# A change to a kernel

A Trainium2 kernel in Tile. Each change is traced through the code before it is run; then its result is given, and at the end why.

## The inputs

From the reference program:

~~~python
D_MODEL = 1024
BATCH = 1
SEQ = 1024
DEPTH = 1
CHUNK = 64
SUB = 16
N_SUB = CHUNK // SUB
EPS = 1e-6
A_HEADS = 8
A_DK = 128
A_KEY = A_HEADS * A_DK
A_DV = D_MODEL // A_HEADS
B_HEADS = 4
B_KEY = D_MODEL // 2
B_DK = B_KEY // B_HEADS
B_DV = D_MODEL // B_HEADS
B_RANK = 16
B_GATE_NORM = 16.0
C_HEADS = 8
C_DK = 128
C_KEY = C_HEADS * C_DK
C_DV = D_MODEL // C_HEADS
C_CONV = 4
C_QKV = 2 * C_KEY + D_MODEL
D_FF = 4 * D_MODEL
N_BRANCH = 3
SPLITS = (A_KEY, A_KEY, D_MODEL, D_MODEL,
          B_KEY, B_KEY, D_MODEL, B_RANK, D_MODEL,
          C_QKV, C_HEADS, C_HEADS, D_MODEL,
          N_BRANCH * D_MODEL)
N_IN = 2 * A_KEY + 2 * D_MODEL + 2 * B_KEY + 2 * D_MODEL + B_RANK + C_QKV + 2 * C_HEADS + D_MODEL + N_BRANCH * D_MODEL
kernel_name = 'hybrid_hgrn2_gla_gdn_encoder'
_first_inputs = setup_inputs
_narrow_inputs = setup_inputs
~~~

The reference program's inputs, by name, type and shape:

~~~text
x: float32 [1, 1024, 1024]
ln_mix_pre: float32 [1, 1024]
ln_mix_post: float32 [1, 1024]
ln_mlp_pre: float32 [1, 1024]
ln_mlp_post: float32 [1, 1024]
w_in: float32 [1, 1024, 14368]
hgrn_lb_logits: float32 [1, 1024]
gla_w_gk: float32 [1, 16, 512]
gla_b_gk: float32 [1, 512]
gdn_conv: float32 [1, 4, 3072]
gdn_a_log: float32 [1, 8]
gdn_dt_bias: float32 [1, 8]
hgrn_onorm: float32 [1, 128]
gla_onorm: float32 [1, 256]
gdn_onorm: float32 [1, 128]
w_out: float32 [1, 1024, 1024]
w_up: float32 [1, 1024, 4096]
w_down: float32 [1, 4096, 1024]
~~~

## The kernel

This version passes the check below. Parts that the changes do not touch are left out, as marked.

~~~python
from contextlib import ExitStack
import numpy as np
import concourse.bass as bass
import concourse.tile as tile
from concourse import mybir
from concourse._compat import with_exitstack
F32 = mybir.dt.float32
F32R = mybir.dt.float32r
I32 = mybir.dt.int32
AF = mybir.ActivationFunctionType
ALU = mybir.AluOpType
AX = mybir.AxisListType
PSUM = bass.MemoryType.PSUM
DRAM = bass.MemoryType.DRAM
P = 128
T = 1024
D = 1024
NK = 8
# ... lines 19 to 24 stand in the diff
OFF = {}
_o = 0
for _n, _w in (("aq", 1024), ("af", 1024), ("av", 1024), ("ag", 1024), ("bq", 512), ("bk", 512), ("bv", 1024),
               ("gk", 16), ("bg", 1024), ("cq", 1024), ("ck", 1024), ("cv", 1024), ("ca", 8), ("cb", 8),
               ("cg", 1024), ("am", 1024), ("bm", 1024), ("cm", 1024)):
    OFF[_n] = _o
    _o += _w
def _cols(name, start, n):
# ... lines 33 to 37 left out
for _g in range(4):
    if _g:
        W256["VA", _g] = [_cols("av", 256 * _g, 256)]
    W256["VB", _g] = [_cols("bv", 256 * _g, 256)]
    W256["B", _g] = [_cols("bq", 128 * _g, 128), _cols("bk", 128 * _g, 128)]
    for _j in range(2):
        _h = 2 * _g + _j
        W128["A", _h] = [_cols("aq", 128 * _h, 128)]
        W256["C", _h] = [_cols("cq", 128 * _h, 128), _cols("cv", 128 * _h, 128)]
        for _b in "abc":
            W256["G" + _b, _h] = [_cols(_b + "g", 128 * _h, 128), _cols(_b + "m", 128 * _h, 128)]
I256 = {k: i for i, k in enumerate(W256)}
I128 = {k: i for i, k in enumerate(W128)}
def layout(inputs):
# ... lines 52 to 58 left out
    def percol(v):
        return np.ascontiguousarray(v.reshape(-1, P).T)
# ... lines 61 to 63 left out
    masks = np.zeros((P, 6, 64), np.float32)
    masks[:, 0] = i[:, None] == 2 * np.arange(64)[None]
    masks[:, 1] = i[:, None] // 2 == np.arange(64)[None]
    for n, h in enumerate(LEVELS[2:]):
        blk = np.arange(64)[None] // h
        masks[:, 2 + n] = (i[:, None] // (2 * h) == blk) & (i[:, None] % (2 * h) < h)
# ... lines 70 to 75 left out
    return {
        "x": f["x"].reshape(T, D),
# ... lines 78 to 89 left out
        "conv": np.ascontiguousarray(f["gdn_conv"][0].reshape(4, 24, P).transpose(2, 1, 0)),
        "alog": rows(f["gdn_a_log"][0]),
        "dtb": rows(f["gdn_dt_bias"][0]),
        "masks": masks,
        "consts": consts,
    }
class Pipe:
    def __init__(self, ctx, tc, a, out):
        self.tc, self.nc, self.a, self.out = tc, tc.nc, a, out
        pool = lambda name, bufs=1, **k: ctx.enter_context(tc.tile_pool(name=name, bufs=bufs, **k))
        self.const = pool("const")
        self.hold = ExitStack()
        self.hp = self.hold.enter_context(tc.tile_pool(name="h", bufs=1, side="right"))
        self.dram = pool("scratch", space=DRAM)
        self.psum = ctx.enter_context(ExitStack())
        self.banks = ExitStack()
        self.pj = self.banks.enter_context(tc.tile_pool(name="pj", bufs=5, space=PSUM))
        self.mx = self.banks.enter_context(tc.tile_pool(name="mx", bufs=3, space=PSUM))
# ... lines 108 to 110 left out
    def name(self, s):
        self.n += 1
        return f"{s}_{self.n}"
    def scratch(self, s, shape):
        return self.dram.tile(list(shape), F32, name=self.name(s))
    def bank(self, s="mx"):
        return self.mx.tile([P, 512], F32, name=self.name(s), tag="mx")
    def pbank(self):
        return self.pj.tile([P, 512], F32, name=self.name("pj"), tag="pj")
    def m(self, s):
        return self.mp.tile([P, SLOT], F32, name=self.name(s), tag="m")
    def c(self, s):
# ... lines 123 to 130 stand in the diff
        return self.nc.scalar.copy(hi, raw), self.nc.vector.tensor_tensor(lo, raw, hi, ALU.subtract)
    def load_w(self, src, nk, width, late=None):
        with self.tc.high_priority(offset=self.ahead):
            return self._load_w(src, nk, width, late)
    def _load_w(self, src, nk, width, late):
        per = 1024 // width
        out = []
        for c in range(0, nk, per):
            m = min(per, nk - c)
# ... lines 140 to 146 stand in the diff
        return out
    def product(self, bank, stat, mov, close=True, opened=False, more=False):
        n = len(stat)
        def mm(x, y, first, last):
            self.nc.tensor.matmul(bank, x, y, start=first and not (opened or more), stop=last and close, skip_group_check=more)
        for k in range(n):
            (sh, sl), (mh, ml) = stat[k], mov[k]
            mm(sh, mh, k == 0, False)
            mm(sh, ml, False, False)
            mm(sl, mh, False, k == n - 1)
    def rsqrt(self, x, n):
# ... lines 158 to 160 left out
        v.tensor_scalar(y.bitcast(I32), y.bitcast(I32), -1.0, float(0x5F3759DF), ALU.mult, ALU.add)
        v.tensor_scalar(x, x, -0.5, None, ALU.mult)
        for i in range(3):
            v.tensor_tensor(t, y, y, ALU.mult)
            v.tensor_tensor(t, t, x, ALU.mult)
            v.scalar_tensor_tensor(x if i == 2 else y, t, 1.5, y, ALU.add, ALU.mult)
    def soon(self):
        return self.tc.high_priority(offset=self.evac)
    def rstd(self, ms, eps):
# ... lines 170 to 172 left out
        v.tensor_scalar(h, ms, eps, -0.5, ALU.add, ALU.mult)
# ... lines 174 to 176 left out
        v.scalar_tensor_tensor(h, t, 1.5, y, ALU.add, ALU.mult)
        return h
def load_consts(p):
# ... lines 180 to 182 left out
    p.ident, p.tri, p.neg, p.ones = (cs[:, i, :] for i in range(4))
# ... lines 184 to 186 left out
def load_more(p):
    nc, c, a = p.nc, p.const, p.a
    mk = c.tile([P, 6, 64], F32, name="mk")
    nc.sync.dma_start(mk, a["masks"])
    p.masks = mk.bitcast(I32)
# ... lines 192 to 195 left out
    p.conv = c.tile([P, 24, 4], F32, name="conv")
    nc.sync.dma_start(p.conv, a["conv"])
    nc.vector.tensor_scalar(p.onorm, p.onorm, 0.5, None, ALU.mult)
def lower_bound(p):
# ... lines 200 to 208 left out
    v.tensor_scalar(om, lb, -1.0, 1.0, ALU.mult, ALU.add)
    p.lb, p.om = lb, om
def stage_in(p):
    nc, v = p.nc, p.nc.vector
    hi = p.hp.tile([P, NK, T], F32R, name="hT_hi", tag="hi")
    lo = p.hp.tile([P, NK, T], F32R, name="hT_lo", tag="lo")
    p.h = (hi, lo)
    def front(t):
        xs = []
        for j in range(2):
            xt = p.stage.tile([P, D], F32, name=p.name("x_in"), tag="x_in", bufs=4)
            with p.tc.high_priority(offset=p.ahead + 100 if t == 0 else 0):
                nc.sync.dma_start(xt, p.a["x"][(t + j) * P:(t + j + 1) * P, :])
            xs.append(xt)
# ... lines 223 to 231 left out
    def back(t, xs):
        dst = slice(t * P, (t + 2) * P)
# ... lines 234 to 250 left out
def h_moving(p, half):
    s = slice(half * 512, half * 512 + 512)
    return [(p.h[0][:, k, s], p.h[1][:, k, s]) for k in range(NK)]
# ... lines 254 to 256 left out
def channel(w, j):
    return [(hi[:, j * P:(j + 1) * P], lo[:, j * P:(j + 1) * P]) for hi, lo in w]
def bc(ap, shape):
    return ap.broadcast_to(list(shape))
def small_part(p):
# ... lines 262 to 265 left out
    for half in range(2):
        b = p.bank("smT")
        for c in range(4):
            nc.tensor.transpose(b[0:16, c * P:(c + 1) * P], p.narrow[:, half * 4 + c, 0:16], p.ident)
        s = p.m("sm")[0:16, :512]
        act.copy(s, b[0:16, :])
        sm.append(s)
# ... lines 273 to 276 left out
    def decay_exp(heads):
        for hd in heads:
            for half in range(2):
                b = p.bank("fb")
                nc.tensor.matmul(b, wgk[:, hd * P:(hd + 1) * P], sm[half], start=True, stop=True)
                x, t = p.e("fbx"), p.m("fbt")[:, :512]
                act.activation(x, b, AF.Identity, bias=p.bgk[:, hd:hd + 1])
                act.activation(t, x, AF.Abs)
                act.activation(t, t, AF.Exp, scale=-1.0)
                fb.append((hd, half, x, t))
# ... lines 287 to 290 left out
    def decay_end():
        for hd, half, x, t in fb:
            act.activation(x, x, AF.Exp, scale=1.0 / 16.0)
            p.fbd[hd, half] = p.scratch("fb", [P, 512])
            nc.scalar.dma_start(p.fbd[hd, half], x)
        fb.clear()
    p.dtd, p.fbd = {}, {}
# ... lines 298 to 302 left out
    v.tensor_tensor(u3, cab[:, :, 0, :].rearrange("p c h -> p h c"), bc(p.dtb.unsqueeze(2), [P, 8, 8]), ALU.add)
    act.activation(t1, u, AF.Abs)
    act.activation(t1, t1, AF.Exp, scale=-1.0)
    decay_exp(range(4))
    act.activation(t1, t1, AF.Ln, bias=1.0)
    v.scalar_tensor_tensor(u, u, 0.0, t1, ALU.max, ALU.add)
    v.tensor_scalar(ea, ea, -1.0, None, ALU.mult)
    v.tensor_tensor(la.rearrange("p (h c) -> p h c", h=8), u3, bc(ea.unsqueeze(2), [P, 8, 8]), ALU.mult)
    decay_log()
    b = p.bank("cum")
# ... lines 313 to 330 left out
    for h in range(8):
        for half in range(2):
            bb = p.e("browb").rearrange("p (c i) -> p c i", c=4)
            r0 = h * 8 + half * 4
            nc.sync.dma_start(bb, p.brow[r0:r0 + 4, :].partition_broadcast(P))
            for c in range(4):
                v.scalar_tensor_tensor(bb[:, c, :], bb[:, c, :], p.bcol[:, r0 + c:r0 + c + 1], p.neg,
                                       ALU.subtract, ALU.add)
            act.activation(bb, bb, AF.Exp)
            d = p.scratch("dt", [P, 4, P])
            nc.scalar.dma_start(d, bb)
# ... lines 342 to 370 stand in the diff
            kb = p.bank("kk")
            for c in range(4):
                kc = ks[:, c * P:(c + 1) * P]
                nc.tensor.matmul(kb[:, c * P:(c + 1) * P], kc, kc, start=True, stop=True)
            dt = p.m("dt_in")[:, :512]
            nc.sync.dma_start(dt.rearrange("p (c i) -> p c i", c=4), p.dtd[h, half])
            nt = p.m("nt")[:, :512]
# ... lines 378 to 384 left out
def solve_part(p):
    nc, v = p.nc, p.nc.vector
    keep = lambda n, s=64: p.const.tile([P, s], F32, name=n)
    def turn(x, dst):
# ... lines 389 to 392 left out
        b = p.bank("turn")
        nc.tensor.matmul(b[:, 0:64], w, p.fold, start=True, stop=True)
        v.tensor_copy(dst, b[:, 0:64])
    p.early.close()
    yp = p.early.enter_context(p.tc.tile_pool(name="solve", bufs=1, reuse_waits="tile"))
# ... lines 398 to 403 left out
    v.tensor_scalar(rows, diag, EPS, None, ALU.add)
# ... lines 405 to 412 left out
    v.tensor_tensor(sv, sv, bc(brows.unsqueeze(1), [P, 64, 64]), ALU.mult)
    yield
    v.tensor_tensor(sv, sv, bc(rows.unsqueeze(2), [P, 64, 64]), ALU.mult)
    v.memset(diag, 1.0)
    yield
    for j in range(1, 63):
        n = 63 - j
        lim = 512 // n
        for c0 in range(0, j, lim):
            m = min(lim, j - c0)
            t3 = yp.tile([P, 512], F32, name=p.name("sv_t"), tag="sv_t", bufs=2)[:, :m * n].rearrange("p (c i) -> p c i", c=m)
            v.tensor_tensor(t3, bc(sv[:, j, j + 1:64].unsqueeze(1), [P, m, n]),
                            bc(sv[:, c0:c0 + m, j:j + 1], [P, m, n]), ALU.mult)
            v.tensor_tensor(sv[:, c0:c0 + m, j + 1:64], sv[:, c0:c0 + m, j + 1:64], t3, ALU.add)
        yield
    p.zsd = p.scratch("zs", [P, 64, 64])
    nc.sync.dma_start(p.zsd, sv)
    p.xsd = p.scratch("xs", [64, 64, 64])
    for i0 in range(0, 64, 8):
        xt = p.m("xt")[0:64, :512].rearrange("p (i j) -> p i j", i=8)
        v.tensor_copy(xt, sv[0:64].rearrange("p j i -> p i j")[:, i0:i0 + 8, :])
        nc.sync.dma_start(p.xsd[:, i0:i0 + 8, :], xt)
# ... lines 435 to 527 stand in the diff
    o = p.m("o")[:, :512]
    act.copy(o.rearrange("p (c i) -> p c i", c=per), ob)
    o3 = o.rearrange("p (c i) -> p c i", c=per)
    for j in range(per):
        junk = p.gp.tile([P, 256], F32, name=p.name("junk"), tag="gt")
        act.activation(junk[:, :dv], o3[:, j, :], AF.Square, accum_out=ss_out[:, c0 + j:c0 + j + 1])
        o_out.append(o3[:, j, :])
def decay_part(p, w, pair):
    nc, act = p.nc, p.nc.scalar
    for j in range(2):
        h = 2 * pair + j
        for half in range(2):
            b = p.pbank()
            p.product(b, channel(w, j), h_moving(p, half))
            f, k = p.m("f")[:, :512], p.m("k")[:, :512]
            with p.soon():
                act.activation(f, b, AF.Sigmoid)
                act.activation(k, b, AF.Sigmoid, scale=-1.0)
            act.activation(f, f, AF.Identity, scale=p.om[:, h:h + 1], bias=p.lb[:, h:h + 1])
            act.activation(k, k, AF.Identity, scale=p.om[:, h:h + 1])
            p.fad[h, half], p.kad[h, half] = p.scratch("fa", [P, 512]), p.scratch("ka", [P, 512])
            nc.scalar.dma_start(p.fad[h, half], f)
            nc.scalar.dma_start(p.kad[h, half], k)
def even(t):
    return t.rearrange("p (i two) -> p i two", two=2)[:, :, 0]
def odd(t):
    return t.rearrange("p (c i two) -> p c i two", c=4, two=2)[:, :, :, 1]
def first64(t):
# ... lines 556 to 592 stand in the diff
        for j in range(2):
            p.product(b[:, j, :], h_stationary(p, t + j), w)
        yield t, b
def first_project(p, w, ready):
    tiles = []
    p.narrow = p.m("narrow")[:, :256].rearrange("p (t n) -> p t n", t=8)
    for t in range(8):
# ... lines 600 to 603 left out
        b = p.pbank()
        p.product(b[:, :288], h_stationary(p, t), w)
        with p.soon():
            p.nc.scalar.copy(vt[:, t % 4, :], b[:, 0:256])
            p.nc.vector.tensor_copy(p.narrow[:, t, :], b[:, 256:288])
        tiles.append(vt[:, t % 4, :])
    return tiles
def v_project(p, w):
    tiles = []
    for t, b in token_pairs(p, w):
        if t % 4 == 0:
            vt = p.w4("v").rearrange("p (t n) -> p t n", t=4)
        with p.soon():
            p.nc.scalar.copy(vt[:, t % 4:t % 4 + 2, :], b)
# ... lines 618 to 634 stand in the diff
    col = lambda t: t[:, r0:r0 + 4]
    three = lambda t: t.rearrange("p (c i) -> p c i", c=4)
    k, dt, xl, eb = (p.c(n) for n in ("k_in", "dt_in", "xl", "eb"))
    z3 = three(p.m("z")[:, :512])
    nc.gpsimd.memset(z3[64:128, :, 0:64], 0.0)
    nc.sync.dma_start(k, p.ksd[h, half])
    nc.sync.dma_start(three(dt), p.dtd[h, half])
# ... lines 642 to 647 left out
    v.tensor_tensor(x3[0:64, 1], x3[0:64, 1], bc(col(p.rk)[0:64].unsqueeze(2), [64, 4, 64]), ALU.mult)
    b = p.bank("VT").rearrange("p (c i) -> p c i", c=4)
    for c in range(4):
        mm(b[64:128, c, 0:64], x3[0:64, 1, c, :], x3[0:64, 0, c, :], start=True, stop=True)
    vt = x3[64:128, 0]
    v.tensor_tensor(vt, b[64:128, :, 0:64], bc(col(p.nrb)[64:128].unsqueeze(2), [64, 4, 64]), ALU.mult)
    b = p.bank("Z12").rearrange("p (c i) -> p c i", c=4)
    for c in range(4):
        mm(b[0:64, c, 0:64], vt[:, c, :], z3[64:128, c, 64:128], start=True, stop=True)
    v.tensor_copy(z3[0:64, :, 64:128], b[0:64, :, 0:64])
    b = p.bank("kTc")
    for c in range(4):
        nc.tensor.transpose(b[:, c * P:(c + 1) * P], k[:, c * P:(c + 1) * P], p.ident)
    kd, vb = p.c("kd"), p.m("vb")[:, :512]
    v.tensor_tensor(three(kd), three(b), bc(col(p.skd).unsqueeze(2), [P, 4, P]), ALU.mult)
    b = p.bank("vTc")
    for c in range(4):
        nc.tensor.transpose(b[:, c * P:(c + 1) * P], vv[:, c * P:(c + 1) * P], p.ident)
    v.tensor_tensor(three(vb), three(b), bc(col(p.beta).unsqueeze(2), [P, 4, P]), ALU.mult)
    at = p.m("atc")[:, :512]
    b = p.bank("kq")
    for c in range(4):
        mm(b[:, c * P:(c + 1) * P], k[:, c * P:(c + 1) * P], q[:, c * P:(c + 1) * P], start=True, stop=True)
    for c in range(4):
        s = slice(c * P, (c + 1) * P)
        v.scalar_tensor_tensor(at[:, s], b[:, s], p.rk[:, r0 + c:r0 + c + 1], dt[:, s], ALU.mult, ALU.mult)
    sq, qd = p.m("sq")[:, :512], p.m("qd")[:, :512]
    act.activation(sq, q, AF.Square)
    b = p.bank("ssq")
    for c in range(4):
        mm(b[:, c:c + 1], sq[:, c * P:(c + 1) * P], p.ones[:, 0:1], start=True, stop=True)
    v.tensor_copy(sq_out, b[:, 0:4])
    v.tensor_tensor(qd, q, eb, ALU.mult)
    ob = p.bank("oc").rearrange("p (c i) -> p c i", c=4)
    vn = p.m("vn")[:, :512]
    for c in range(4):
        s = slice(c * P, (c + 1) * P)
        begun = not (half == 0 and c == 0)
        last = half == 1 and c == 3
        b = p.bank("vS")
        if begun:
            mm(b[:, P:2 * P], k[:, s], st[0][:, :P], start=True, stop=True)
            mm(ob[:, c, :], qd[:, s], st[0][:, :P], start=True, stop=False)
            v.scalar_tensor_tensor(vb[:, s], b[:, P:2 * P], p.skbe[:, r0 + c:r0 + c + 1], vb[:, s], ALU.mult, ALU.add)
        mm(b[:, 0:P], z3[:, c, :], vb[:, s], start=True, stop=True)
        act.copy(vn[:, s], b[:, 0:P])
        if not last:
            b = p.bank("dS")
            mm(b[:, 0:P], kd[:, s], vn[:, s], start=True, stop=True)
        mm(ob[:, c, :], at[:, s], vn[:, s], start=not begun, stop=True)
        if not last:
            new = p.sp.tile([P, 256], F32, name=p.name("S"), tag="S")
            if begun:
                v.scalar_tensor_tensor(new[:, :P], st[0][:, :P], p.alast[:, r0 + c:r0 + c + 1], b[:, 0:P],
                                       ALU.mult, ALU.add)
            else:
                v.tensor_copy(new[:, :P], b[:, 0:P])
            st[0] = new
    evac_o(p, ob, 4, P, 0, o_out, ss_out)
def gates(p, w, onorm, o, rstd, y, first, store):
    nc, v, act = p.nc, p.nc.vector, p.nc.scalar
    for t, b in token_pairs(p, w):
        sg = p.gp.tile([P, 2, 256], F32, name=p.name("gs"), tag="gs")
        with p.soon():
            act.activation(sg[:, :, 0:128], b[:, :, 0:128], AF.Silu)
            act.activation(sg[:, :, 128:256], b[:, :, 128:256], AF.Tanh, scale=0.5)
        gt = p.gp.tile([P, 2, 128], F32, name=p.name("gt"), tag="gt")
        v.scalar_tensor_tensor(gt, sg[:, :, 128:256], 1.0, sg[:, :, 0:128], ALU.add, ALU.mult)
        v.tensor_tensor(gt, gt, bc(onorm.unsqueeze(1), [P, 2, 128]), ALU.mult)
        y2 = y[t // 4][:, t % 4:t % 4 + 2, :]
        for j in range(2):
            dst = y2[:, j, :] if first else gt[:, j, :]
            v.scalar_tensor_tensor(dst, o[t + j], rstd[:, t + j:t + j + 1], gt[:, j, :], ALU.mult, ALU.mult)
        if not first:
            v.tensor_tensor(y2, y2, gt, ALU.add)
        if store is not None:
            nc.sync.dma_start(store[t * P:(t + 2) * P, :].rearrange("(t p) n -> p t n", p=P), y2)
ORDER = """
first small lb d0 a00 A00 VB0 k0 k1 k2 k3 a01 d1 inv1 d2 A01 inv12 b0 B0 Ga00 d3 inv18 Ga01 Gb00 solved
# ... lines 727 to 730 left out
def mixers(p):
# ... lines 732 to 735 left out
    p.yab = [[p.scratch("yab", [T, P]) for _ in range(2)] for _ in range(4)]
    p.ksd, p.ntd, p.yd, p.fad, p.kad, p.ylast = {}, {}, {}, {}, {}, {}
    for g in range(3):
        p.yd[g] = [p.scratch("y", [T, P]) for _ in range(2)]
# ... lines 740 to 742 left out
    def advance(n):
        def run():
            for _ in range(n):
                next(solver, None)
        return [(None, run)]
    def solved():
# ... lines 749 to 752 left out
        p.cp = p.late.enter_context(p.tc.tile_pool(name="cp", bufs=10, reuse_waits="tile"))
    G = [{} for _ in range(4)]
    def start(g):
        for n, w in (("ra", 16), ("rb", 8), ("rc", 16), ("sq", 16)):
            G[g][n] = p.rp.tile([P, w], F32, name=p.name(n), tag=n)
        G[g]["oa"], G[g]["ob"], G[g]["oc"] = [[], []], [[]], [[], []]
    def values(n, g):
        def run(w):
            G[g][n] = v_project(p, w)
        return [(w256((n, g)), run)]
    def a_in(g, j):
        def run(w):
            G[g]["A", j] = a_project(p, w, 2 * g + j)
        return [(w128(("A", 2 * g + j)), run)]
    def b_in(g):
        def run(w):
            G[g]["B"] = b_project(p, w, g)
        return [(w256(("B", g)), run)]
    def c_in(g, j):
        def run(w):
            G[g]["C", j] = c_project(p, w, 2 * g + j)
        return [(w256(("C", 2 * g + j)), run)]
    def mix_a(g, j):
# ... lines 776 to 794 stand in the diff
            st = [None]
            for half in range(2):
                q, vv = G[g]["C", j][half]
                s = slice(j * 8 + half * 4, j * 8 + half * 4 + 4)
                delta_rule(p, st, q, vv, 2 * g + j, half, G[g]["oc"][j], G[g]["rc"][:, s], G[g]["sq"][:, s])
        return [(None, run)]
    def gate(branch, g, j):
        def run(w):
            H = G[g]
            n = "r" + branch
            if (n, "done") not in H:
                H[n, "done"] = True
                if branch == "c":
                    e = EPS * DK
                    v.tensor_scalar(H["sq"], H["sq"], e, e * EPS, ALU.mult, ALU.add)
                    v.scalar_tensor_tensor(H["rc"], H["rc"], 1.0 / 128, H["sq"], ALU.mult, ALU.add)
                else:
                    v.tensor_scalar(H[n], H[n], 1.0 / (128 if branch == "a" else 256), EPS, ALU.mult, ALU.add)
                p.rsqrt(H[n], 8 if branch == "b" else 16)
            if branch == "b":
                o, r = [x[:, j * P:(j + 1) * P] for x in H["ob"][0]], H["rb"]
                on = p.onorm[:, 128 + j * P:256 + j * P]
            else:
                o, r = H["o" + branch][j], H[n][:, 8 * j:8 * j + 8]
                on = p.onorm[:, 0:128] if branch == "a" else p.onorm[:, 384:512]
            if ("y", j) not in H:
                H["y", j] = [p.m("y")[:, :512].rearrange("p (t n) -> p t n", t=4) for _ in range(2)]
                H["n", j] = 0
                if branch == "c":
                    for i in range(2):
                        nc.sync.dma_start(H["y", j][i],
                                          p.yab[g][j][i * 512:(i + 1) * 512, :].rearrange("(t p) n -> p t n", p=P))
                    H["n", j] = 2
            H["n", j] += 1
            store = H["n", j] == 2 and p.yab[g][j] or None
            if H["n", j] == 3:
                if g < 3:
                    store = p.yd[g][j]
                else:
                    p.ylast[j] = H["y", j]
            gates(p, w, on, o, r, H["y", j], H["n", j] == 1, store)
            if H["n", j] > 1:
                del H["y", j]
        return [(w256(("G" + branch, 2 * g + j)), run)]
# ... lines 839 to 844 left out
    def first():
        with p.tc.tile_pool(name="stage", bufs=1) as p.stage:
# ... lines 847 to 850 left out
            G[0]["VA"] = first_project(p, loaded.pop(order[0]), lambda: next(stage))
        p.early = ExitStack()
        p.ep = p.early.enter_context(p.tc.tile_pool(name="early", bufs=8, reuse_waits="tile"))
        load_more(p)
    parts = {"a": a_in, "A": mix_a, "b": b_in, "B": mix_b, "c": c_in, "C": mix_c,
             "VA": lambda g: values("VA", g), "VB": lambda g: values("VB", g), "d": decays,
# ... lines 857 to 864 left out
    order = [i for i, s in enumerate(steps) if s[0] is not None]
# ... lines 866 to 869 left out
    for i, (w, fn) in enumerate(steps):
        if fn is None:
            continue
        if w is None:
# ... lines 874 to 878 left out
def out_proj(p):
    nc, v, act = p.nc, p.nc.vector, p.nc.scalar
    hi = p.hp.tile([P, NK, T], F32R, name="h2_hi", tag="hi")
    lo = p.hp.tile([P, NK, T], F32R, name="h2_lo", tag="lo")
# ... lines 883 to 885 left out
    for n in range(2):
# ... lines 887 to 889 left out
        rows.append(r)
    p.x1d = [p.scratch("x1", [P, D]) for _ in range(8)]
    def lift(t):
# ... lines 893 to 898 left out
        for c in range(2):
            b = p.bank("yT")
            for k in range(4):
                nc.tensor.transpose(b[:, k * P:(k + 1) * P], src[4 * c + k], p.ident)
            yh = p.mp.tile([P, SLOT], F32R, name=p.name("yh"), tag="m")[:, :512]
            yl = p.mp.tile([P, SLOT], F32R, name=p.name("yl"), tag="m")[:, :512]
# ... lines 905 to 907 left out
    def mult(yT):
        banks = []
        for c in range(2):
            b = p.pbank()
            p.product(b, yT, w[c])
            banks.append(b)
        return banks
    def residual(t, banks):
        e, ms = p.tiny("e_o", 1), p.tiny("ms_o", 2)
        xs = []
        for c in range(2):
            x, z = p.first.tile([P, 512], F32, name=p.name("x_res"), tag="first"), p.m("mixed")[:, :512]
            nc.sync.dma_start(x, p.a["x"][t * P:(t + 1) * P, c * 512:(c + 1) * 512])
            act.activation(z, banks[c], AF.Square, scale=D ** -0.5, accum_out=ms[:, c:c + 1])
            xs.append((x, z))
        v.tensor_scalar(e, ms[:, 0:1], EPS, None, ALU.add)
        r = p.rstd(ms[:, 1:2], e)
        e, ms = p.tiny("e_2", 1), p.tiny("ms_2", 2)
        for c, (x, z) in enumerate(xs):
            v.scalar_tensor_tensor(z, banks[c], r, rows[0][c], ALU.mult, ALU.mult)
            v.tensor_tensor(x, z, x, ALU.add)
            nc.sync.dma_start(p.x1d[t][:, c * 512:(c + 1) * 512], x)
            act.activation(z, x, AF.Square, scale=D ** -0.5, accum_out=ms[:, c:c + 1])
        v.tensor_scalar(e, ms[:, 0:1], EPS, None, ALU.add)
        r = p.rstd(ms[:, 1:2], e)
        for c, (x, z) in enumerate(xs):
            v.scalar_tensor_tensor(z, x, r, rows[1][c], ALU.mult, ALU.mult)
        return [z for _, z in xs]
    def turn(t, h2):
        for c in range(2):
            b = p.bank("h2T")
            for k in range(4):
                nc.tensor.transpose(b[:, k * P:(k + 1) * P], h2[c][:, k * P:(k + 1) * P], p.ident)
            b3 = b.rearrange("p (k i) -> p k i", k=4)
            d = (slice(None), slice(4 * c, 4 * c + 4), slice(t * P, (t + 1) * P))
            p.split(b3, hi[d], lo[d])
    yT = [lift(0), lift(1)]
    banks = mult(yT.pop(0))
    h2 = None
    for t in range(8):
        done = residual(t, banks)
        if t < 6:
            yT.append(lift(t + 2))
        if t < 7:
            banks = mult(yT.pop(0))
# ... lines 953 to 956 left out
    p.h = (hi, lo)
    ups()
def up_first(p):
    act = p.nc.scalar
    w = []
    with p.tc.high_priority(offset=p.ahead):
        for q in range(0, 4, 2):
            raw = p.w4("wraw")
            p.nc.sync.dma_start(raw.rearrange("p (k n) -> p k n", n=512), p.a["wup"][0][:, q:q + 2, :])
            for i in range(2):
# ... lines 967 to 974 stand in the diff
        p.u0 = {}
        for j in range(2):
            for i in range(2):
                b = p.pbank()
                stat = [(hi[:, k * P:(k + 1) * P], lo[:, k * P:(k + 1) * P]) for hi, lo in w[2 * i:2 * i + 2] for k in range(4)]
                p.product(b, stat, h_moving(p, j))
                t = p.first.tile([P, 512], F32, name=p.name("u0"), tag="first")
                act.activation(t, b, AF.Relu)
                act.activation(t, t, AF.Square)
                p.u0[i, j] = t
    return run
def mlp(p):
    nc, v, act = p.nc, p.nc.vector, p.nc.scalar
    ps_pool = p.psum.enter_context(p.tc.tile_pool(name="ps", bufs=8, space=PSUM, reuse_waits="tile"))
    left = ExitStack()
    wp = left.enter_context(p.tc.tile_pool(name="mw", bufs=WTILES, reuse_waits="tile"))
    upper = ExitStack()
    up = upper.enter_context(p.tc.tile_pool(name="mu", bufs=UTILES, reuse_waits="tile"))
    comb = ExitStack()
    cp = comb.enter_context(p.tc.tile_pool(name="comb", bufs=1, side="right", reuse_waits="tile"))
    def bank():
        return ps_pool.tile([P, 512], F32, name=p.name("ps"), tag="ps")
    def wt(s, dt=F32):
        return wp.tile([P, 512], dt, name=p.name(s), tag="mw")
    def ut(s):
        return up.tile([P, 512], F32, name=p.name(s), tag="mu")
    def halves(raw):
        hi, lo = wt("whi", F32R), wt("wlo", F32R)
        p.split(raw, hi, lo)
        return hi, lo
    def add(dst, x, y):
        v.tensor_tensor(dst, x, y, ALU.add)
    def sub(dst, x, y):
        v.tensor_tensor(dst, x, y, ALU.subtract)
    hi, lo = p.h
    def block(kh, j):
        r = (slice(None), slice(4 * kh, 4 * kh + 4), slice(512 * j, 512 * j + 512))
        return hi[r], lo[r]
    B = {"11": block(0, 0), "12": block(0, 1), "21": block(1, 0), "22": block(1, 1)}
    T = {}
    for n in ("T1", "T2", "T3"):
        T[n] = tuple(cp.tile([P, 4, 512], F32R, name=n + x) for x in ("hi", "lo"))
    T["T4"] = B["12"]
    def combine(k):
        r = {}
        for n in ("11", "12", "21", "22"):
            r[n] = ut("r" + n)
            add(r[n], B[n][0][:, k, :], B[n][1][:, k, :])
# ... lines 1023 to 1026 left out
        for n, x in (("T1", "11"), ("T3", "12"), ("T2", "22")):
            p.split(r[x], T[n][0][:, k, :], T[n][1][:, k, :])
# ... lines 1029 to 1040 left out
    def spread(m, c):
# ... lines 1042 to 1046 left out
        add(s1, a21, a22)
# ... lines 1048 to 1050 left out
        for i, t in enumerate((s1, s2, s3, s4)):
# ... lines 1052 to 1060 left out
    def up_plain(raws):
        w = [[halves(x) for x in raw] for raw in raws]
        c = [{} for _ in raws]
        for j in range(2):
            for m, wm in enumerate(w):
                for i in range(2):
                    bk = bank()
# ... lines 1068 to 1124 left out
    dp = right.enter_context(p.tc.tile_pool(name="dw", bufs=1, side="right", reuse_waits="tile"))
    def cached(n, kk):
        return dp.tile([P, 512], F32, name=p.name(n), tag=f"{n}{kk}")
    def acc(s):
# ... lines 1129 to 1166 left out
    def step(an, bn, kk):
# ... lines 1168 to 1172 left out
        with p.tc.high_priority(offset=p.ahead // 2):
            out = []
            for raw in (u, operand(bn, kk, get)):
                hi, lo = wt("whi", F32R), wt("wlo", F32R)
                marks = p.split(raw, hi, lo)
                out.append((hi, lo))
# ... lines 1179 to 1181 left out
    def series(banks, an, bn, more, last=0, after=None):
        held = []
        for kk in range(16):
            (u, w), marks = step(an, bn, kk)
            if after is not None and 0 <= kk - DEPTH < 4:
                with p.tc.issue_after(marks[0].ins), p.tc.issue_after(marks[1].ins):
                    after(kk - DEPTH)
            if kk >= 16 - last:
                held.append((u, w))
                continue
            for tt in range(4):
                p.product(banks[tt], tiles(u, tt), [w], opened=kk > 0, more=more, close=kk == 15)
        for tt in range(4 if last else 0):
            for i, (u, w) in enumerate(held):
                p.product(banks[tt], tiles(u, tt), [w], opened=True, more=more, close=i == last - 1)
    def partial(t, z, ms, c):
        act.activation(spare(t, 2), z, AF.Square, scale=D ** -0.5, accum_out=ms[:, c:c + 1])
    def spare(t, i):
        return cached("c", t % 4 * 4 + i)
    def finish(t, zs, x1, ms, first):
        v.tensor_scalar(ms[:, 2:3], ms[:, first:first + 1], EPS, None, ALU.add)
        r = p.rstd(ms[:, 1 - first:2 - first], ms[:, 2:3])
        for c in (first, 1 - first):
            s = slice(c * 512, (c + 1) * 512)
            o = spare(t, 3) if t > 3 and c != first else zs[c]
            v.scalar_tensor_tensor(o, zs[c], r, row[:, s], ALU.mult, ALU.mult)
            v.tensor_tensor(o, o, x1[c], ALU.add)
# ... lines 1209 to 1214 left out
    X, Z = [bank() for _ in range(4)], [bank() for _ in range(4)]
    series(X, "A11", "B11", False)
    series(Z, "S1", "T1", False, 0, lambda tt: act.copy(q1[tt], X[tt]))
    nc.sync.dma_start(row, p.a["lnrow"][2])
    series(X, "S2", "T2", True, 0, lambda tt: act.copy(q5[tt], Z[tt]))
    series(Z, "S4", "B22", True, 0, lambda tt: act.copy(u2[tt], X[tt]))
    series(X, "S3", "T3", True, 0, lambda tt: add(u2[tt], Z[tt], u2[tt]))
    Y = [bank() for _ in range(4)]
    series(Y, "A12", "B21", False, 0, lambda tt: add(q5[tt], X[tt], q5[tt]))
    low = []
    def high(tt):
        ms, hs = p.tiny("ms_f", 3), p.tiny("ms_g", 3)
        add(q1[tt], Y[tt], q1[tt])
# ... lines 1228 to 1231 left out
        low.append((hs, residual(4 + tt)))
# ... lines 1233 to 1236 left out
        finish(4 + tt, [X[tt], q5[tt]], x1, hs, 1)
    right.close()
    left.close()
@with_exitstack
def hybrid_encoder_kernel(ctx: ExitStack, tc: tile.TileContext, a: dict, out: bass.AP):
    p = Pipe(ctx, tc, a, out)
    p.tp = ctx.enter_context(tc.tile_pool(name="tiny", bufs=12))
    p.eps = p.const.tile([P, 1], F32, name="eps")
# ... lines 1245 to 1252 stand in the diff
            p.late.close()
        p.first = p.hold.enter_context(tc.tile_pool(name="first", bufs=4, side="right", reuse_waits="tile"))
        p.wq = mid.enter_context(tc.tile_pool(name="wq", bufs=5, reuse_waits="tile"))
        out_proj(p)
    p.banks.close()
    mlp(p)
_INS = ['x', 'ln_mix_pre', 'ln_mix_post', 'ln_mlp_pre', 'ln_mlp_post', 'w_in', 'hgrn_lb_logits', 'gla_w_gk',
        'gla_b_gk', 'gdn_conv', 'gdn_a_log', 'gdn_dt_bias', 'hgrn_onorm', 'gla_onorm', 'gdn_onorm', 'w_out',
        'w_up', 'w_down']
def kernel(**inputs):
# ... lines 1263 to 1270 left out
    out = nc.dram_tensor("out_0_dram", (T, D), F32, kind="ExternalOutput").ap()
# ... lines 1272 to 1274 left out
    return r.results[0]["out_0_dram"].reshape(1, T, D)
~~~

## The check

Each version is built for the chip and then run in the instruction-level simulator with its race detector on. The run must end, and the outputs must be finite and agree with the reference within bounds. A version can fail by a data race, a semaphore race, a deadlock, NaN or inf, wrong values, a read of memory that it has not written, or a refusal by the build. The simulator fills memory that was never written with NaN and refuses most reads of bytes that still belong to an earlier tile. Tile gives a tile its slot at its first write; tiles of one tag take their slots in the order in which the code first writes them, while other ready work may be reordered; a deadlock over slots is found when the kernel is built.

## Change 1, to the kernel above

~~~diff
--- before.py
+++ after.py
@@ -19,6 +19,7 @@
 EPS = 1e-6
 DK = 128
 SLOT = 516
+BIG = 1028
 NEG = -1e30
 LEVELS = (0, 1, 2, 4, 8, 16)
 WTILES, UTILES, UIN, DEPTH, PLAIN = 26, 10, 6, 5, 3
@@ -123,8 +124,10 @@
         return self.cp.tile([P, 512], F32, name=self.name(s), tag="c")
     def e(self, s):
         return self.ep.tile([P, 512], F32, name=self.name(s), tag="e")
+    def big(self, s, dt=F32, n=1024):
+        return self.wp.tile([P, BIG], dt, name=self.name(s), tag="w")[:, :n]
     def w4(self, s, dt=F32):
-        return self.wp.tile([P, 1024], dt, name=self.name(s), tag="w")
+        return self.big(s, dt)
     def tiny(self, s, n):
         return self.tp.tile([P, 64], F32, name=self.name(s), tag="tiny")[:, :n]
     def split(self, raw, hi, lo):
@@ -140,7 +143,7 @@
             raw = self.w4("wraw")[:, :m * width]
             self.nc.sync.dma_start(raw.rearrange("p (k n) -> p k n", n=width), src[:, c:c + m, :])
             pool = late if late is not None and c >= nk // 2 else self.wp
-            hi, lo = (pool.tile([P, 1024], F32R, name=self.name(n), tag="w")[:, :m * width] for n in ("whi", "wlo"))
+            hi, lo = (pool.tile([P, BIG], F32R, name=self.name(n), tag="w")[:, :m * width] for n in ("whi", "wlo"))
             self.split(raw, hi, lo)
             for k in range(m):
                 out.append((hi[:, k * width:(k + 1) * width], lo[:, k * width:(k + 1) * width]))
@@ -342,29 +345,32 @@
             p.dtd[h, half] = d
         if h % 2:
             yield
-def conv_silu(p, bank, ct, prev, s):
+def conv_silu(p, project, ct, s):
     nc, v, act = p.nc, p.nc.vector, p.nc.scalar
-    pad, acc = p.m("pad"), p.m(s)[:, :512]
-    if prev is None:
-        v.memset(pad[:, 0:3], 0.0)
-    else:
-        v.tensor_copy(pad[:, 0:3], prev[:, 512:515])
-    with p.soon():
-        act.copy(pad[:, 3:515], bank)
-        act.activation(acc, bank, AF.Identity, scale=p.conv[:, ct, 3:4])
+    pad, acc = p.big("pad", n=BIG), p.big(s)
+    v.memset(pad[:, 0:3], 0.0)
+    for half in range(2):
+        b, t = project(half), slice(half * 512, half * 512 + 512)
+        with p.soon():
+            act.copy(pad[:, 3 + half * 512:515 + half * 512], b)
+            act.activation(acc[:, t], b, AF.Identity, scale=p.conv[:, ct, 3:4])
     for j in range(3):
-        v.scalar_tensor_tensor(acc, pad[:, j:j + 512], p.conv[:, ct, j:j + 1], acc, ALU.mult, ALU.add)
+        v.scalar_tensor_tensor(acc, pad[:, j:j + T], p.conv[:, ct, j:j + 1], acc, ALU.mult, ALU.add)
     act.activation(acc, acc, AF.Silu)
-    return acc, pad
+    return acc
+def projected(p, w):
+    def run(half):
+        b = p.pbank()
+        p.product(b, w, h_moving(p, half))
+        return b
+    return run
 def keys_part(p, w, pair):
     nc, v = p.nc, p.nc.vector
     for j in range(2):
         h = 2 * pair + j
-        pad = None
+        full = conv_silu(p, projected(p, channel(w, j)), 8 + h, "ks")
         for half in range(2):
-            b = p.pbank()
-            p.product(b, channel(w, j), h_moving(p, half))
-            ks, pad = conv_silu(p, b, 8 + h, pad, "ks")
+            ks = full[:, half * 512:half * 512 + 512]
             d = p.scratch("ks", [P, 512])
             nc.scalar.dma_start(d, ks)
             p.ksd[h, half] = d
@@ -435,93 +441,97 @@
     yield
 def blocks(t, h):
     return t.rearrange("p (n two h) -> p n two h", two=2, h=h)
-def linear_attention(p, st, q, qx, k, f, v_at, dv, half, o_out, ss_out):
+def linear_attention(p, q, qx, k, f, v_at, dv, o_out, ss_out):
     nc, v, act, mm = p.nc, p.nc.vector, p.nc.scalar, p.nc.tensor.matmul
-    at = p.m("at")[:, :512]
+    at = p.big("at")
+    st = None
     nc.gpsimd.memset(at, 0.0)
-    at3 = at.rearrange("p (c i) -> p c i", c=4)
-    k3 = k.rearrange("p (c i) -> p c i", c=4)
-    q3 = q.rearrange("p (c i) -> p c i", c=4)
-    def put(lev, h, data):
-        dst = at.rearrange("p (c n two h) -> p c n two h", c=4, two=2, h=h)
-        dst = dst[:, :, :, 0 if lev == 0 else 1, :]
+    at3 = at.rearrange("p (c i) -> p c i", c=8)
+    k3 = k.rearrange("p (c i) -> p c i", c=8)
+    q3 = q.rearrange("p (c i) -> p c i", c=8)
+    def put(lev, h, data, c=slice(0, 8)):
+        dst = at.rearrange("p (c n two h) -> p c n two h", c=8, two=2, h=h)
+        dst = dst[:, c, :, 0 if lev == 0 else 1, :]
         n = 64 // h
-        mask = bc(p.masks[:, lev, :].rearrange("p (n h) -> p n h", h=h).unsqueeze(1), [P, 4, n, h])
+        mask = bc(p.masks[:, lev, :].rearrange("p (n h) -> p n h", h=h).unsqueeze(1), [P, c.stop - c.start, n, h])
         v.copy_predicated(dst, mask, data.rearrange("p c (n h) -> p c n h", h=h))
     def update(h):
         fb, qb, kb = blocks(f, h), blocks(q, h), blocks(k, h)
-        n = 256 // h
+        n = 512 // h
         first, second = fb[:, :, 0, h - 1:h], fb[:, :, 1, h - 1:h]
         v.tensor_tensor(qb[:, :, 1, :], qb[:, :, 1, :], bc(first, [P, n, h]), ALU.mult)
         v.tensor_tensor(kb[:, :, 0, :], kb[:, :, 0, :], bc(second, [P, n, h]), ALU.mult)
         v.tensor_tensor(second, second, first, ALU.mult)
-    b = p.bank("E").rearrange("p (c i) -> p c i", c=4)
-    for c in range(4):
+    b = p.bank("E").rearrange("p (c i) -> p c i", c=8)
+    for c in range(8):
         mm(b[:, c, 0:64], k3[:, c, :], q3[:, c, 0:128:2], start=True, stop=True)
     put(0, 1, b[:, :, 0:64])
     f2, q2, k2 = blocks(f, 1), blocks(q, 1), blocks(k, 1)
     fe, fo = f2[:, :, 0, 0], f2[:, :, 1, 0]
     v.tensor_tensor(k2[:, :, 0, 0], k2[:, :, 0, 0], fo, ALU.mult)
     v.tensor_tensor(q2[:, :, 0, 0], q2[:, :, 0, 0], fe, ALU.mult)
-    qx0 = qx.rearrange("p (c s i) -> p c s i", c=4, s=2)
-    fo4 = f.rearrange("p (c i two) -> p c i two", c=4, two=2)[:, :, :, 1]
-    qo4 = q.rearrange("p (c i two) -> p c i two", c=4, two=2)[:, :, :, 1]
+    qx0 = qx.rearrange("p (c s i) -> p c s i", c=8, s=2)
+    fo4 = f.rearrange("p (c i two) -> p c i two", c=8, two=2)[:, :, :, 1]
+    qo4 = q.rearrange("p (c i two) -> p c i two", c=8, two=2)[:, :, :, 1]
     v.tensor_tensor(qo4, qx0[:, :, 0, :], fo4, ALU.mult)
     v.tensor_tensor(q2[:, :, 1, 0], q2[:, :, 1, 0], fe, ALU.mult)
     v.tensor_tensor(fo, fo, fe, ALU.mult)
     v.tensor_copy(qx0[:, :, 1, :].rearrange("p c (n h) -> p c n h", h=2),
-             q.rearrange("p (c n two h) -> p c n two h", c=4, two=2, h=2)[:, :, :, 1, :])
-    b = p.bank("L12").rearrange("p (c i) -> p c i", c=4)
-    for c in range(4):
-        mm(b[:, c, :], k3[:, c, :], qx[:, c * P:(c + 1) * P], start=True, stop=True)
-    put(1, 1, b[:, :, 0:64])
-    put(2, 2, b[:, :, 64:128])
+             q.rearrange("p (c n two h) -> p c n two h", c=8, two=2, h=2)[:, :, :, 1, :])
+    for c0 in (0, 4):
+        b = p.bank("L12").rearrange("p (c i) -> p c i", c=4)
+        for j in range(4):
+            c = c0 + j
+            mm(b[:, j, :], k3[:, c, :], qx[:, c * P:(c + 1) * P], start=True, stop=True)
+        put(1, 1, b[:, :, 0:64], slice(c0, c0 + 4))
+        put(2, 2, b[:, :, 64:128], slice(c0, c0 + 4))
     update(2)
     for lev, h in ((3, 4), (4, 8), (5, 16)):
-        b = p.bank("L").rearrange("p (c i) -> p c i", c=4)
-        qb = q.rearrange("p (c n two h) -> p c n two h", c=4, two=2, h=h)
-        for c in range(4):
+        b = p.bank("L").rearrange("p (c i) -> p c i", c=8)
+        qb = q.rearrange("p (c n two h) -> p c n two h", c=8, two=2, h=h)
+        for c in range(8):
             mm(b[:, c, 0:64], k3[:, c, :], qb[:, c, :, 1, :], start=True, stop=True)
         put(lev, h, b[:, :, 0:64])
         update(h)
-    b = p.bank("L32").rearrange("p (c i) -> p c i", c=4)
-    for c in range(4):
+    b = p.bank("L32").rearrange("p (c i) -> p c i", c=8)
+    for c in range(8):
         for s in (0, 64):
             mm(b[s:s + 32, c, 0:32], k3[:, c, s:s + 32], q3[:, c, s + 32:s + 64], start=True, stop=True)
     for s in (0, 64):
         act.copy(at3[s:s + 32, :, s + 32:s + 64], b[s:s + 32, :, 0:32])
     update(32)
-    b = p.bank("L64").rearrange("p (c i) -> p c i", c=4)
-    for c in range(4):
+    b = p.bank("L64").rearrange("p (c i) -> p c i", c=8)
+    for c in range(8):
         mm(b[0:64, c, 0:64], k3[:, c, 0:64], q3[:, c, 64:128], start=True, stop=True)
     act.copy(at3[0:64, :, 64:128], b[0:64, :, 0:64])
     update(64)
-    b = p.bank("kT")
-    for c in range(4):
-        nc.tensor.transpose(b[:, c * P:(c + 1) * P], k3[:, c, :], p.ident)
-    kt = p.m("kT")[:, :512]
-    act.copy(kt, b)
+    kt = []
+    for c0 in (0, 4):
+        b = p.bank("kT")
+        for j in range(4):
+            nc.tensor.transpose(b[:, j * P:(j + 1) * P], k3[:, c0 + j, :], p.ident)
+        t = p.m("kT")[:, :512]
+        act.copy(t, b)
+        kt += [t[:, j * P:(j + 1) * P] for j in range(4)]
     per = 512 // dv
-    for c0 in range(0, 4, per):
+    for c0 in range(0, 8, per):
         sb = p.bank("Sd").rearrange("p (c i) -> p c i", c=per)
         ob = p.bank("o").rearrange("p (c i) -> p c i", c=per)
         for j in range(per):
-            c = c0 + j
-            mm(sb[:, j, :], kt[:, c * P:(c + 1) * P], v_at(half * 4 + c), start=True, stop=True)
+            mm(sb[:, j, :], kt[c0 + j], v_at(c0 + j), start=True, stop=True)
         for j in range(per):
             c = c0 + j
-            begun = not (half == 0 and c == 0)
-            mm(ob[:, j, :], at3[:, c, :], v_at(half * 4 + c), start=True, stop=not begun)
-            if begun:
-                mm(ob[:, j, :], q3[:, c, :], st[0][:, :dv], start=False, stop=True)
-            if not (half == 1 and c == 3):
+            mm(ob[:, j, :], at3[:, c, :], v_at(c), start=True, stop=c == 0)
+            if c:
+                mm(ob[:, j, :], q3[:, c, :], st[:, :dv], start=False, stop=True)
+            if c < 7:
                 new = p.sp.tile([P, 256], F32, name=p.name("S"), tag="S")
-                if begun:
-                    v.scalar_tensor_tensor(new[:, :dv], st[0][:, :dv], f[:, c * P + 127:c * P + 128], sb[:, j, :],
+                if c:
+                    v.scalar_tensor_tensor(new[:, :dv], st[:, :dv], f[:, c * P + 127:c * P + 128], sb[:, j, :],
                                            ALU.mult, ALU.add)
                 else:
                     v.tensor_copy(new[:, :dv], sb[:, j, :])
-                st[0] = new
+                st = new
         evac_o(p, ob, per, dv, c0, o_out, ss_out)
 def evac_o(p, ob, per, dv, c0, o_out, ss_out):
     nc, act = p.nc, p.nc.scalar
@@ -556,37 +566,34 @@
     return t.rearrange("p (c s i) -> p c s i", c=4, s=2)[:, :, 0, :]
 def a_project(p, w, h):
     nc, act = p.nc, p.nc.scalar
-    out = []
+    q, qx, k, f = (p.big(n) for n in ("q", "qx", "k", "f"))
     for half in range(2):
+        t = slice(half * 512, half * 512 + 512)
         b = p.pbank()
         p.product(b, w, h_moving(p, half))
-        q, qx, k, f = (p.m(n)[:, :512] for n in ("q", "qx", "k", "f"))
         with p.soon():
-            act.activation(even(q), even(b), AF.Silu)
-            act.activation(first64(qx), odd(b), AF.Silu)
-        nc.sync.dma_start(k, p.kad[h, half])
-        nc.sync.dma_start(f, p.fad[h, half])
-        out.append((q, qx, k, f))
-    return out
+            act.activation(even(q[:, t]), even(b), AF.Silu)
+            act.activation(first64(qx[:, t]), odd(b), AF.Silu)
+        nc.sync.dma_start(k[:, t], p.kad[h, half])
+        nc.sync.dma_start(f[:, t], p.fad[h, half])
+    return q, qx, k, f
 def b_project(p, w, h):
     nc, act = p.nc, p.nc.scalar
-    out = []
+    q, qx, k, f = (p.big(n) for n in ("q", "qx", "k", "f"))
     for half in range(2):
+        t = slice(half * 512, half * 512 + 512)
         bq = p.pbank()
         p.product(bq, channel(w, 0), h_moving(p, half))
-        q, qx = p.m("q")[:, :512], p.m("qx")[:, :512]
         s = DK ** -0.5
         with p.soon():
-            act.activation(even(q), even(bq), AF.Copy, scale=s)
-            act.activation(first64(qx), odd(bq), AF.Copy, scale=s)
+            act.activation(even(q[:, t]), even(bq), AF.Copy, scale=s)
+            act.activation(first64(qx[:, t]), odd(bq), AF.Copy, scale=s)
         bk = p.pbank()
         p.product(bk, channel(w, 1), h_moving(p, half))
-        k, f = p.m("k")[:, :512], p.m("f")[:, :512]
         with p.soon():
-            act.copy(k, bk)
-        nc.sync.dma_start(f, p.fbd[h, half])
-        out.append((q, qx, k, f))
-    return out
+            act.copy(k[:, t], bk)
+        nc.sync.dma_start(f[:, t], p.fbd[h, half])
+    return q, qx, k, f
 def token_pairs(p, w):
     for t in range(0, 8, 2):
         b = p.pbank().rearrange("p (t n) -> p t n", t=2)
@@ -618,17 +625,8 @@
         tiles += [vt[:, t % 4, :], vt[:, t % 4 + 1, :]]
     return tiles
 def c_project(p, w, h):
-    out = []
-    pq = pv = None
-    for half in range(2):
-        b = p.pbank()
-        p.product(b, channel(w, 0), h_moving(p, half))
-        q, pq = conv_silu(p, b, h, pq, "cq")
-        b = p.pbank()
-        p.product(b, channel(w, 1), h_moving(p, half))
-        vv, pv = conv_silu(p, b, 16 + h, pv, "cv")
-        out.append((q, vv))
-    return out
+    q, vv = (conv_silu(p, projected(p, channel(w, i)), i * 16 + h, n) for i, n in enumerate(("cq", "cv")))
+    return [(q[:, s], vv[:, s]) for s in (slice(0, 512), slice(512, 1024))]
 def delta_rule(p, st, q, vv, h, half, o_out, ss_out, sq_out):
     nc, v, act, mm = p.nc, p.nc.vector, p.nc.scalar, p.nc.tensor.matmul
     r0 = h * 8 + half * 4
@@ -776,19 +774,12 @@
         def run():
             if "oa" not in G[g]:
                 start(g)
-            st = [None]
-            for half in range(2):
-                q, qx, k, f = G[g]["A", j][half]
-                linear_attention(p, st, q, qx, k, f, lambda t: G[g]["VA"][t][:, j * 128:(j + 1) * 128], 128, half,
-                                 G[g]["oa"][j], G[g]["ra"][:, j * 8 + half * 4:j * 8 + half * 4 + 4])
+            linear_attention(p, *G[g].pop(("A", j)), lambda t: G[g]["VA"][t][:, j * 128:(j + 1) * 128], 128,
+                             G[g]["oa"][j], G[g]["ra"][:, j * 8:j * 8 + 8])
         return [(None, run)]
     def mix_b(g):
         def run():
-            st = [None]
-            for half in range(2):
-                q, qx, k, f = G[g]["B"][half]
-                linear_attention(p, st, q, qx, k, f, lambda t: G[g]["VB"][t], 256, half,
-                                 G[g]["ob"][0], G[g]["rb"][:, half * 4:half * 4 + 4])
+            linear_attention(p, *G[g].pop("B"), lambda t: G[g]["VB"][t], 256, G[g]["ob"][0], G[g]["rb"][:, 0:8])
         return [(None, run)]
     def mix_c(g, j):
         def run():
@@ -967,8 +958,8 @@
                 if q + i == 0:
                     hi, lo = (p.mp.tile([P, SLOT], F32R, name=p.name(n), tag="m")[:, :512] for n in ("whi", "wlo"))
                 else:
-                    both = (p.wq if q == 0 else p.wp).tile([P, 1024], F32R, name=p.name("wboth"), tag="w")
-                    hi, lo = both[:, :512], both[:, 512:]
+                    both = (p.wq if q == 0 else p.wp).tile([P, BIG], F32R, name=p.name("wboth"), tag="w")
+                    hi, lo = both[:, :512], both[:, 512:1024]
                 p.split(raw[:, i * 512:(i + 1) * 512], hi, lo)
                 w.append((hi, lo))
     def run():
@@ -1245,8 +1236,8 @@
     p.nc.vector.memset(p.eps, EPS)
     p.nc.scalar.activation(p.tiny("warm", 1), p.eps, AF.Sqrt)
     with ExitStack() as mid:
-        p.wp = mid.enter_context(tc.tile_pool(name="w", bufs=15))
-        p.mp = mid.enter_context(tc.tile_pool(name="m", bufs=20))
+        p.wp = mid.enter_context(tc.tile_pool(name="w", bufs=16))
+        p.mp = mid.enter_context(tc.tile_pool(name="m", bufs=17))
         with ExitStack() as mix:
             p.sp, p.gp, p.rp = (mix.enter_context(tc.tile_pool(name=n, bufs=b)) for n, b in (("sp", 4), ("gp", 2), ("rp", 2)))
             mixers(p)
~~~

### Trace

1. The diff in order.
 - `BIG = 1028`; `big` and `w4` draw tag "w" tiles of 1028 floats.
 - `_load_w` uses BIG tiles.
 - `conv_silu` takes a projector and works on all 1024 tokens, with pad and acc in tag "w". `keys_part` slices the result.
 - `linear_attention` runs 8 chunks in one call.
 - `a_project` and `b_project` fill four big tiles; `c_project` returns slices of two.
 - `mix_a` and `mix_b` pop their operands.
 - `wboth` becomes BIG with `lo = both[:, 512:1024]`.
 - Pool w goes 15 to 16, pool m 20 to 17.

2. Space. Before: 15·4096 + 20·2064 = 61440 + 41280 = 102720 B per partition. After: 16·4112 + 17·2064 = 65792 + 35088 = 100880 B. The two pools shrink by 1840 B. Before rounding, the wq pool (5 slots of 4112) grows by 80 B. Rounding each slot to 32 B gives 66048 + 35360 = 101408 against 61440 + 41600 = 103040, still smaller.

3. Convolution. `pad[:, 0:3]` is zeroed; half 0 writes 3:515, half 1 writes 515:1027. Taps read `pad[:, j:j + T]`: j=0 reads 0:1024, j=1 reads 1:1025, j=2 reads 2:1026. Is any unwritten byte read? Column 1027 is neither written nor read, so none. Token 512 at j=0 reads pad 512, which is token 509: the old carry `prev[:, 512:515]` held exactly those tokens. `T` in this function is the module's 1024; the local `T` dict lives only in `mlp`. acc is written in both halves by Identity before the in-place taps. Channel indices are h and 16+h from `i * 16 + h`, and keys keep 8+h.

4. Projection. For half 1, t = 512:1024. `even(q[:, t])` covers even columns; `first64(qx[:, t])` rearranges 512 columns as c=4, s=2, i=64 and writes s=0 of chunks 4..7. k and f are filled by DMA or copy per half. Who writes odd columns of q? `v.tensor_tensor(qo4, qx0[:, :, 0, :], fo4, ALU.mult)` does, over 8 chunks, before `q2[:, :, 1, 0]` is read. The first matmul reads only `q3[:, c, 0:128:2]`, the even columns. qx s=1 is filled by the `tensor_copy` before L12 reads all of qx. The order question closes.

5. PSUM shapes. Banks E, L, L32 and L64 become [P, 8, 64] = 512 floats, one 2 KiB bank. Each slot holds 64 columns and receives at most 64. L12 needs 128 columns a chunk, so it keeps c=4 and loops c0 = 0, 4; `put(..., slice(c0, c0 + 4))` picks the matching rows of at, and the mask broadcasts to 4. For h=2: dst is [P,4,32,2], mask the same, data "p c (n h)" the same. Update(2) comes after both trips, so both read the same level of k and qx.

6. Could `start=True` of one column range spoil another? The Trainium skill says first_mm clears status bits over the bank and quadrants, not data. These groups are single matmuls, so nothing accumulates across them. In ob, `at3` with start=True is followed at once by the state matmul with start=False on the same columns, before the next chunk's start. For c=0 the group stops alone. PE completes matmuls in program order, so the sums hold.

7. Updates. n = 512//h with `blocks(t, h)` on 1024 columns gives 1024/(2h) = 512/h groups: h=64 gives 8. `f[:, c * P + 127:c * P + 128]` is then the chunk's total decay for c up to 6. The state is made for c < 7 and used for c ≥ 1, equal to the old half/c conditions.

8. Outputs. For A, per=4: c0 = 0, 4, and ss columns c0+j fill 0..7 of `ra[:, j*8:j*8+8]`. For B, per=2: c0 = 0,2,4,6 fill rb 0:8. o_out grows in token order to 8. kt holds eight slices in two m tiles; c0+j indexes 0..7. The pops match the keys ("A", j) and "B", each stored once before its mix.

9. Deadlock in tag m. Does 17 starve? Counted together, though not all live at once, B's 8 operand tiles, an at and a kT, four "o" outputs and four oa tiles were formerly 4+8+1+1+4 = 18. Now it is 4 + 2 kT + 4 = 10. The C path loses q, vv and pads from m as well. In `out_proj` usage is unchanged: ylast 4, two transposed sets 8, z 2, old h2 2, first weights 2 is 18, plus loads in unseen lines. That exceeds 17, but are all needed at once? `mult` frees a set of four and needs only pj banks; `turn` frees h2 and needs only an mx bank. So an allocation that waits has a release that needs no later m tile.

10. Deadlock in tag w. A 256-wide weight set lasts four slots plus a raw; VA and VB last two each. With one set prefetched, k0 holds 2+2+4+4 = 12, leaving 4 for pad and ks. During d1 and d2 with a01 alive: 2+2+4+4 = 12, then the next set's hi0, lo0, raw1, hi1, lo1 reach 17. The seventeenth waits for d1's product, which needs pj banks and m tiles only, so it is released. b0: VB 2 + weights 4 + next 4 + operands 4 = 14; then at replaces freed weights. A01: VA 2 + VB 2 + A 4 + next 4 + at = 13.

11. The prefetch depth (lines 866 to 878) and the rest of ORDER are left out. A depth of two sets would fill k0 with 2+2+4+4+4 = 16 before pad and ks. The printed lines do not show that depth, so this remains a possibility only.

12. Engine legality. The memset of at is GpSimd on SBUF; PSUM is read by ACT and DVE only. `pad` is full width BIG; `both` splits into two 512 halves. All matmul outputs stay within 512 columns. Tile orders the shared slots by its tracked accesses, a half-tile slice included.

13. Forecast. Indices, shapes, first writes and state carry agree. The riskiest new access is the odd half of q over eight chunks, closed by the `qo4` line. The remaining doubt is slots of tag w under the unseen prefetch, ranked as possible and not certain. A pass is expected.

Verdict before the run: it passes the check (chance of passing: 75 in 100).

### Result

The version passed the check. It also gave the right result on a Trainium2 chip.

## Why change 1 passed

A near version deadlocked:

~~~text
DeadlockException: Deadlock detected!
Tile vn_1365_8694 (needed by I-8700, InstTensorCopy from kernel.py::691) is waiting for a slot of tag 'm' of pool 'm' (bufs=13); all of that tag's slots are held by atc_1359_8673, o_1149_7347, o_1156_7365, o_1163_7383, o_1169_7399, o_1275_8398, o_1308_8510, o_1343_8623, qd_1362_8684, vb_1357_8665, y_1231_8065, y_1232_8066, z_1352_8637.
Tile gs_1465_9468 (needed by I-9469, InstActivation from kernel.py::710) is waiting for a slot of tag 'gs' of pool 'gp' (bufs=2); all of that tag's slots are held by gs_1459_9350, gs_1462_9409.
[cut]
~~~

From that version to this one:

~~~diff
--- before.py
+++ after.py
@@ -1237,6 +1237,6 @@
     p.nc.scalar.activation(p.tiny("warm", 1), p.eps, AF.Sqrt)
     with ExitStack() as mid:
-        p.wp = mid.enter_context(tc.tile_pool(name="w", bufs=18))
-        p.mp = mid.enter_context(tc.tile_pool(name="m", bufs=13))
+        p.wp = mid.enter_context(tc.tile_pool(name="w", bufs=16))
+        p.mp = mid.enter_context(tc.tile_pool(name="m", bufs=17))
         with ExitStack() as mix:
             p.sp, p.gp, p.rp = (mix.enter_context(tc.tile_pool(name=n, bufs=b)) for n, b in (("sp", 4), ("gp", 2), ("rp", 2)))
~~~

The easiest break is the slot count of tag "m", cut from 20 to 17. It holds because the change also moves long-lived users of that tag out: `pad` and `acc` in `conv_silu`, `q`, `qx`, `k`, `f` in `a_project` and `b_project`, and `at` now come from `p.big`, in tag "w" with 16 slots. What stays in "m" fits `bufs=17`.

The near version differs only in the two pool lines: 18 for "w" and 13 for "m". Its message lists 13 holders: seven `o`, two `y`, and `z`, `vb`, `atc`, `qd`. The last four belong to `delta_rule`, which still needs `vn` to use them: `mm(ob[:, c, :], at[:, s], vn[:, s], ...)` reads `atc`, and the `vn` copy is what waits. So those four cannot be released before a fourteenth slot is given. The `o` and `y` tiles go only through `gates`, where a `gs` tile waits too, likely behind the same block; the message does not name the whole chain.

With 17 and the same thirteen tiles held, `vn` would be the fourteenth, and the `o` that `evac_o` writes afterwards at most the fifteenth. The rule, that a waiting tile needs a slot whose release does not depend on it, comes from the message.

The trace in hindsight. The forecast was right. Steps 3 to 8 decided the values: indices, first writes and state carry. 

Step 9 asked the right question but stopped short: it says the C path "loses q, vv and pads" and never counts `z`, `vb`, `atc`, `qd`, `vn` beside the held `o` and `y`, a set of 14 with `vn`, one more than the 13 slots of the near run. Steps 10 and 11 rested on the left-out prefetch lines; the clean build settles their doubt, and no cycle of tag "w" exists at 16.

To carry over. When a change moves tiles between tags and cuts a pool's `bufs`, count for each remaining user of the tag the tiles that must be live together, including results held for a later stage, and check that the next tile still gets a slot.
